# A change to a kernel

A Trainium2 kernel in raw Bass. Each change is traced through the code before it is run; then its result is given, and at the end why.

## The inputs

From the reference program:

~~~python
D_MODEL = 1024
BATCH = 1
SEQ = 2048
DEPTH = 1
DEC_BATCH = 8
DEC_SEQ = 16
PAST_LEN = 1024
CHUNK = 64
Q_BLOCK = 128
FOX_DIM = 64
FOX_HEADS = (D_MODEL // 2) // FOX_DIM
FOX_WIDTH = FOX_HEADS * FOX_DIM
GDN_DK = 128
GDN_DV = 128
GDN_HEADS = (D_MODEL // 2) // GDN_DV
GDN_QK = GDN_HEADS * GDN_DK
GDN_WIDTH = GDN_HEADS * GDN_DV
GDN_CONV_CH = 2 * GDN_QK + GDN_WIDTH
GDN_CONV = 4
MIX_WIDTH = FOX_WIDTH + GDN_WIDTH
D_FF = ((8 * D_MODEL // 3 + 127) // 128) * 128
FFN_CONV = 3
N_IN = 3 * FOX_WIDTH + FOX_HEADS + GDN_CONV_CH + 2 * GDN_HEADS + GDN_WIDTH
EPS = 1e-6
kernel_name = 'hybrid_fox_gdn_convffn_stream_step'
~~~

The reference program's inputs, by name, type and shape:

~~~text
x_prompt: float32 [1, 2048, 1024]
x_sample: float32 [8, 16, 1024]
cache_fox_k: float32 [1, 8, 1024, 8, 64]
cache_fox_v: float32 [1, 8, 1024, 8, 64]
cache_fox_logf: float32 [1, 8, 1024, 8]
state_gdn: float32 [1, 8, 4, 128, 128]
state_gdn_conv: float32 [1, 8, 3, 1536]
state_ffn_conv: float32 [1, 8, 2, 5632]
w_in: float32 [1, 1024, 3600]
b_fox_f: float32 [1, 8]
gdn_conv_w: float32 [1, 4, 1536]
gdn_a_log: float32 [1, 4]
gdn_dt_bias: float32 [1, 4]
gdn_norm_w: float32 [1, 128]
w_o: float32 [1, 1024, 1024]
norm_mix_w: float32 [1, 1024]
norm_ffn_w: float32 [1, 1024]
w_up: float32 [1, 1024, 5632]
ffn_conv_w: float32 [1, 3, 5632]
ffn_conv_b: float32 [1, 5632]
w_down: float32 [1, 2816, 1024]
norm_final_w: float32 [1024]
~~~

## The kernel

This version passes the check below. Parts that the changes do not touch are left out, as marked.

~~~python
from contextlib import ExitStack
import concourse.bass as bass
from concourse import mybir
P = 128
NEG = -1e30
EPS = 1e-6
F32 = mybir.dt.float32
F32R = mybir.dt.float32r
ALU = mybir.AluOpType
ACT = mybir.ActivationFunctionType
AX = mybir.AxisListType
BANK = 512
class Phase:
    def __init__(self, nc, name):
        self.nc, self.name, self.sems, self.stack = nc, name, [], ExitStack()
    def sb(self, name, shape, dt=F32):
        return self.stack.enter_context(self.nc.sbuf_tensor(f"{self.name}_{name}", shape, dt))
    def sem(self, name):
# ... lines 19 to 27 left out
        self.eng, self.sem, self.n = eng, sem, 0
# ... lines 29 to 32 left out
def spread(ap, shape):
    return ap.to_broadcast(list(shape))
def make_constants(nc, c, pool, step, later, upto):
    DB, DS = c["DB"], c["DS"]
    def keep(t, pattern, base, mult, fill=0.0, op=ALU.is_ge):
        step(nc.gpsimd.affine_select(out=t, in_=t, pattern=pattern, base=base, channel_multiplier=mult,
                                     compare_op=op, fill=fill))
    step(nc.gpsimd.memset(c["tri"][:], 1.0))
    keep(c["tri"][:], [[1, P]], 0, -1)
    same = c["same_stream"][:].rearrange("p (b r) -> p b r", r=DS)
# ... lines 43 to 52 left out
    step(nc.gpsimd.memset(c["after"][:], 1.0))
    keep(c["after"][:], [[-1, P]], -1, 1)
# ... lines 55 to 61 stand in the diff
        step(nc.gpsimd.memset(v[:, :, 0, :], -1.0))
        keep(v[:, :, 0, :], [[-2 * s, P // (2 * s)], [0, s]], -s, 1)
        keep(v[:, :, 0, :], [[2 * s, P // (2 * s)], [0, s]], 2 * s - 1, -1)
    v = c["level0_t"][:].rearrange("p (a h) -> p a h", h=2)
    step(nc.gpsimd.memset(c["level0_t"][:], 0.0))
# ... lines 67 to 81 left out
        self.chan_mm, self.chan_raw, self.chan_stored, self.tail_ready, self.tail_stored = (
            parts[n] for n in ("chan_mm", "chan_raw", "chan_stored", "tail_ready", "tail_stored"))
        self.chunks = parts["chunks"]
def project(nc, c, io, bank, ph):
    D, FW, FH, GC, GH, GW, CW = (c[k] for k in ("D", "FW", "FH", "GC", "GH", "GW", "CW"))
    DB, DS, SEQ, NT = c["DB"], c["DS"], c["SEQ"], c["NT"]
# ... lines 88 to 96 left out
    TOK = SEQ + P
# ... lines 98 to 104 left out
    WW = max(b - a for a, b in pieces)
    NQ = FW // P
    weights = pieces + [(ch * P, (ch + 1) * P) for ch in range(NQ)] + [(off_g + ch * P, off_g + (ch + 1) * P) for ch in range(NCH)]
    NW = len(weights)
    CK = 436
    chunks = [(n * CK, CK, False) for n in range(4)] + [(4 * CK, TOK - 4 * CK, True)]
    NK = len(chunks)
    Q = NQ * NK
# ... lines 113 to 120 left out
    rows = ph.sb("rows", [P, NB3, WW])
    GAP = 2144
    with ExitStack() as lent:
        whole, ph.stack = ph.stack, lent
        raw_h, _, raw_l = ph.sb("raw_h", [P, KD, TOK]), ph.sb("gap", [P, GAP]), ph.sb("raw_l", [P, KD, TOK])
        ph.stack = whole
    xh = ph.sb("xh", [P, KD, TOK], F32R)
    with ExitStack() as lent:
        whole, ph.stack = ph.stack, lent
# ... lines 130 to 143 left out
        ph.stack = whole
    with ExitStack() as lent:
        whole, ph.stack = ph.stack, lent
# ... lines 147 to 150 left out
        ph.stack = whole
# ... lines 152 to 163 left out
        n, at = P * KD, (p % 2) * RW
# ... lines 165 to 186 left out
    chan_stored = [ph.sem(f"chan_stored{n}") for n in range(2)]
# ... lines 188 to 198 left out
        name, at, skip = outs[p]
# ... lines 200 to 204 left out
    def conv_parts(s, n):
        _, wide, streams = chunks[n]
# ... lines 207 to 464 left out
    def step(dve, ins, done=True):
        steps[0] += 1
        ins.then_inc(dve_step, 1)
        if done:
            dve.wait_ge(dve_step, steps[0])
    def conv(dve, i, only=None):
# ... lines 471 to 474 left out
        for streams, r, a, lead in conv_parts(i % 2, n)[slice(0, 2) if only is None else slice(only, only + 1)]:
# ... lines 476 to 607 left out
        step = Step(pool, pool_step)
# ... lines 609 to 612 left out
        step(nc.gpsimd.affine_select(out=c["ident"][:], in_=c["ident"][:], pattern=[[-1, P]], base=0,
                                     channel_multiplier=1, compare_op=ALU.not_equal, fill=1.0))
# ... lines 615 to 628 left out
    return Projection(sync=sync, tensor=tensor, scalar=scalar, vector=vector, gpsimd=gpsimd, last_sync=last_sync,
                      last_tensor=last_tensor, last_scalar=last_scalar, last_vector=last_vector, chan_mm=chan_mm,
                      chan_raw=chan_raw, chan_stored=chan_stored, tail_ready=tail_ready, tail_stored=tail_stored,
                      chunks=Q + NCH * NK)
# ... lines 633 to 637 left out
        at = next(programs[n], None)
        if at is None:
            del due[n]
        else:
            due[n] = at
# ... lines 643 to 650 stand in the diff
        GH, GC, DV, DB, SEQ = (c[k] for k in ("GH", "GC", "DV", "DB", "SEQ"))
        self.GH, self.NC = GH, SEQ // P
        self.LEVELS, self.LEVELS_S = 7, 4
        assert (1 << self.LEVELS) == P and (1 << self.LEVELS_S) == c["DS"]
        self.banks = banks
        def wide(name, n=GH):
            return ph.sb("d_" + name, [P, n, P])
        def small(name, n):
            return ph.sb("d_" + name, [P, n])
# ... lines 660 to 666 left out
        self.kn, self.kb, self.qn, self.qG, self.vb, self.kbG, self.kd = (
            wide(n) for n in ("kn", "kb", "qn", "qG", "vb", "kbG", "kd"))
# ... lines 669 to 678 stand in the diff
        self.s = {n: ph.sem("d_" + n) for n in (
# ... lines 680 to 686 stand in the diff
    def levels(self, t):
        return self.LEVELS_S if self.streams(t) else self.LEVELS
# ... lines 689 to 695 stand in the diff
        return self.banks[r if r == 2 or t % 2 == 0 else 1 - r]
    def heads(self, t, r):
        return self.bank[:, self.role(t, r), :].rearrange("p (h n) -> p h n", n=P)
    def at(self, t, r, h):
        return self.bank[:, self.role(t, r), h * P:(h + 1) * P]
# ... lines 701 to 712 left out
    def sync(self, sp):
        s, io, GH, NC = self.s, self.io, self.GH, self.NC
        DV, FW, DB = (self.c[k] for k in ("DV", "FW", "DB"))
# ... lines 716 to 720 left out
        def store(t):
            sp.wait_ge(s["mix_ready"], t + 1)
# ... lines 723 to 725 left out
        sp.wait_ge(self.prj.chan_mm, self.prj.chunks)
        load_z(0)
        sp.dma_start(self.gnorm[:], io["gdn_norm_w"][0].partition_broadcast(P)).then_inc(s["small_loaded"], 16)
        for t in range(NC + 1):
            yield self.start(t) + 30.0
            if t >= 1:
                store(t - 1)
            if t < NC:
# ... lines 734 to 740 stand in the diff
        yield end + 12.0
# ... lines 742 to 752 stand in the diff
        s, c, GH = self.s, self.c, self.GH
        DB, DS = c["DB"], c["DS"]
        ident = c["ident"][:]
# ... lines 756 to 763 left out
        def decay(t):
            tri, mask = (c["tri_s"], self.r.mask_s) if self.streams(t) else (c["tri"], self.r.mask)
# ... lines 766 to 771 left out
        def gate_sums(t):
# ... lines 773 to 776 left out
            if self.streams(t):
                for b in range(DB):
                    mm = pe.matmul(out[:, (2 + b) * GH:(3 + b) * GH], spread(c["stream_rows"][:, b:b + 1], [P, P]), g,
                                   start=True, stop=True)
            mm.then_inc(s["gsum_mm"], 1)
        def pairs(t, r, lhsT, rhs, sem):
# ... lines 783 to 788 stand in the diff
            pe.wait_ge(s["nwt_ready"], t + 1)
            for h in range(GH):
                pe.matmul(self.at(t, 1, h), self.XT[:, h, :], self.vb[:, h, :], start=True, stop=False)
# ... lines 792 to 803 left out
        def both(t, r, first, second, cols, sem):
            for h in range(GH):
                pe.matmul(self.at(t, r, h), first[:, h, :], second[:, h, :], start=True, stop=False)
                for b in range(DB):
                    rows = slice(b * DS, (b + 1) * DS)
# ... lines 809 to 811 left out
        def finish_streams(t):
            end = self.last_at(t)
# ... lines 814 to 839 left out
        for t in range(self.NC + 1):
            at, late = self.start(t), self.start(t) + self.ROOTS
# ... lines 842 to 870 left out
            pe.wait_ge(s["unitT_out"], 4 * t + 2)
            pairs(t, 1, self.knT, self.kbT, "kk_mm")
            yield late + 13.0
            turn_unit(t, 2, self.qn)
            yield late + 13.6
            turn_unit(t, 0, self.qG)
# ... lines 877 to 913 stand in the diff
        s, c, nc, GH, DV = self.s, self.c, self.nc, self.GH, self.c["DV"]
        for t in range(self.NC + 1):
            at, late = self.start(t), self.start(t) + self.ROOTS
            for n, (r, j) in enumerate(((0, 1), (1, 0))):
# ... lines 918 to 933 left out
            for n, (dst, r, due) in enumerate(((self.knT, 2, 10.4), (self.kbT, 0, 11.4), (self.qnT, 2, 14.0),
                                               (self.qGT, 0, 14.8))):
# ... lines 936 to 948 stand in the diff
            nc.scalar.mul(self.nwT[:], self.heads(t, 0), -1.0).then_inc(s["nwt_ready"], 1)
            if self.streams(t):
                yield end + 6.5
                act.wait_ge(s["streamsT_mm"], 1)
                nc.scalar.copy(self.dlT[:], self.heads(t, 1)).then_inc(s["streamsT_ready"], 1)
                yield end + 15.0
                act.wait_ge(s["streamsT_mm"], 2)
                nc.scalar.copy(self.oT[:], self.heads(t, 2)).then_inc(s["streamsT_ready"], 1)
# ... lines 957 to 962 left out
    def gpsimd(self, pool, between):
        s, c, nc, GH, DV = self.s, self.c, self.nc, self.GH, self.c["DV"]
        def inverse_root(out, sums, eps, n, sem, t):
            nc.gpsimd.tensor_scalar(sums[:], sums[:], eps, None, ALU.add).then_inc(s[sem], 1)
            pool.wait_ge(s[sem], 2 * t + 1)
            nc.gpsimd.tensor_tensor(out[:], sums[:], self.half[:, 0:n], ALU.pow).then_inc(s[sem], 1)
        def weigh_z(t):
            pool.wait_ge(s["z_loaded"], 16 * t + 16)
            after(pool, s["mix_ready"], t)
            nc.gpsimd.tensor_tensor(self.zn[:], self.z[:], spread(self.gnorm[:].unsqueeze(1), [P, GH, DV]), ALU.mult) \
                .then_inc(s["zn_ready"], 1)
        def output(t):
            pool.wait_ge(s["o_sum"], t + 1)
# ... lines 976 to 982 stand in the diff
            pool.wait_ge(s["zn_ready"], t + 1)
            nc.gpsimd.tensor_tensor(self.mixed[:], self.on[:], self.zn[:], ALU.mult).then_inc(s["mix_ready"], 1)
        nc.gpsimd.memset(self.half[:], -0.5).then_inc(s["gnorm_ready"], 1)
        pool.wait_ge(s["gnorm_ready"], 1)
        for t in range(self.NC + 1):
# ... lines 988 to 991 left out
            nc.gpsimd.tensor_tensor(self.kbG[:], self.kn[:], self.per_head(self.f_bG[:]), ALU.mult) \
                .then_inc(s["pool_scaled"], 1)
            nc.gpsimd.tensor_tensor(self.kd[:], self.kn[:], self.per_head(self.ex[:, 2 * GH:3 * GH]), ALU.mult) \
                .then_inc(s["pool_scaled"], 1)
# ... lines 996 to 1009 stand in the diff
                    .then_inc(s["gnorm_ready"], 1)
                pool.wait_ge(s["gnorm_ready"], 2)
            else:
                output(t - 1)
            weigh_z(t)
        output(self.NC)
    def vector(self, dve):
# ... lines 1017 to 1023 stand in the diff
            yield at + 1.6
            dve.wait_ge(s["gsum_mm"], t + 1)
            nc.vector.tensor_copy(gs[:, 0:2 * GH], self.bank[:, self.role(t, 2), 0:2 * GH]).then_inc(s["gsum_v"], 1)
            dve.wait_ge(s["gsum_v"], 2 * t + 1)
            tt(gs[:, 2 * GH:], gs[:, GH:2 * GH], gs[:, 0:GH], ALU.subtract).then_inc(s["gsum_v"], 1)
            yield at + 3.6
            dve.wait_ge(s["decay_mm"], t + 1)
            tt(self.dx[:], self.heads(t, 2), self.per_head(gs[:, 0:GH]), ALU.subtract).then_inc(s["decay_v"], 1)
            yield at + 4.0
            dve.wait_ge(s["squares_ready"], 2 * t + 2)
            nc.vector.tensor_reduce(self.ss[:], self.sq[:], AX.X, ALU.add).then_inc(s["sumsq_ready"], 1)
# ... lines 1035 to 1045 left out
            tt(self.f_qG[:], self.f_q[:], ex[:, 0:GH], V).then_inc(s["fac_v"], 1)
            yield late + 8.4
            tt(self.kn[:], self.heads(t, 0), self.per_head(unit[:, GH:]), V).then_inc(s["scaled_ready"], 1)
            yield late + 9.2
            dve.wait_ge(s["fac_v"], 4 * t + 4)
            tt(self.kb[:], self.heads(t, 0), self.per_head(self.f_kb[:]), V).then_inc(s["scaled_ready"], 1)
            yield late + 10.0
            tt(self.qn[:], self.heads(t, 1), self.per_head(self.f_q[:]), V).then_inc(s["scaled_ready"], 1)
            yield late + 10.8
            tt(self.qG[:], self.heads(t, 1), self.per_head(self.f_qG[:]), V).then_inc(s["scaled_ready"], 1)
            yield late + 13.6
# ... lines 1057 to 1077 stand in the diff
            nc.vector.tensor_copy(self.dl[:], self.heads(t, 0 if self.streams(t) else 1)).then_inc(s["delta_ready"], 1)
            if self.streams(t):
                yield end + 9.5
                dve.wait_ge(s["ex_s_ready"], 1)
                dve.wait_ge(s["pool_scaled"], 2 * t + 2)
# ... lines 1083 to 1093 left out
                nc.vector.tensor_reduce(self.so[:], self.osq[:], AX.X, ALU.add).then_inc(s["o_sum"], 1)
        t = self.NC
        end = self.last_at(t)
        for b in range(DB):
# ... lines 1098 to 1105 left out
                                        ALU.mult).then_inc(s["kdb_ready"], 1)
            if b == 1:
# ... lines 1108 to 1114 stand in the diff
        self.nc, self.c, self.io, self.bank, self.r, self.streams, self.prj = nc, c, io, bank, r, streams, prj
        self.rows, self.keys, self.out = banks[0:2], banks[2:4], banks[4]
        FH, FD, SEQ = (c[k] for k in ("FH", "FD", "SEQ"))
        NB = SEQ // P
        self.FH, self.FD, self.NB, self.NG = FH, FD, NB, NB // 4
        self.groups = FH * self.NG
        assert 2 * FD == P and NB * FH == P and 4 * P == BANK
        tok, self.f, self.before = early
        self.ktok, self.q_raw = tok[:, 0], tok[:, 1].rearrange("p n d -> p (n d)")
        self.v = ph.sb("p_v", [P, 2, NB, FD + 1])
        self.k_hi, self.k_lo, self.q_both, self.q_hi = (ph.sb("p_" + n, [rows, 2, SEQ], F32R) for n, rows in (
            ("k_hi", P), ("k_lo", self.KM), ("q_both", P), ("q_hi", self.KM)))
# ... lines 1127 to 1130 left out
        self.top_parts = ph.sb("p_top_parts", [P, 2, 4, self.KM], F32R)
# ... lines 1132 to 1140 left out
    def blocks(self, G):
        return 4 * (G % self.NG + 1)
    def row_width(self, G, i, j):
        return (i + 1) * P if j == G % self.NG else BANK
    def set_times(self):
# ... lines 1146 to 1150 left out
        self.group_at, at = [], 34.0
        for G in range(self.groups):
            self.group_at.append(at)
            at += cost(G) / self.SPEED
        self.end = at
        starts = self.group_at + [at]
        self.key_at, self.first_key = {}, []
        for G in range(self.groups):
# ... lines 1159 to 1163 left out
        uses = [(0.0, ("c", 0)), (4.9, ("c", 1))]
        uses += [(1.0 + 1.5 * n, ("k", 0, n)) for n in range(4)]
        self.q_at = {(0, n): 7.4 + 1.2 * n for n in range(4)}
        for G in range(self.groups):
# ... lines 1168 to 1173 left out
            if g in (1, 2) and h + 1 < self.FH:
                for n in range(4):
                    part = starts[G] + (starts[G + 1] - starts[G]) * (0.1 + 0.17 * n)
                    if g == 1:
# ... lines 1178 to 1184 stand in the diff
    def load_k(self, sp, h):
        cols = slice(h * self.FD, (h + 1) * self.FD)
# ... lines 1187 to 1197 left out
    def sync(self, sp):
        s, io, FD, NB, SEQ = self.s, self.io, self.FD, self.NB, self.c["SEQ"]
# ... lines 1200 to 1209 left out
        sp.wait_ge(s["row_free"], self.use["c", 1] + 1)
        for e in range(2):
# ... lines 1212 to 1218 stand in the diff
        load_c(1)
        for G in range(self.groups):
# ... lines 1221 to 1239 left out
    def edges(self, pool, part):
        s, nc, FD = self.s, self.nc, self.FD
        def step(ins, n):
            ins.then_inc(s["edges_ready"], 1)
# ... lines 1244 to 1253 stand in the diff
            step(nc.gpsimd.memset(self.q_hi[FD:96, 1].bitcast(F32), 1.0), 7)
# ... lines 1255 to 1259 left out
    def rows_tensor(self, pe):
        s, c, NB, FD = self.s, self.c, self.NB, self.FD
        ident = c["ident"][:]
# ... lines 1263 to 1280 left out
        def logits(r, G, i, j):
            h, g = divmod(G, self.NG)
            a, wide = h % 2, self.row_width(G, i, j)
# ... lines 1284 to 1290 stand in the diff
                pe.wait_ge(s[f"crow_loaded{a}"], 16 * (h // 2) + 16)
            pe.matmul(out, self.q_both[:, a, cols], self.k_hi[:, a, keys], start=True, stop=False)
            mm = pe.matmul(out, self.q_hi[0:self.KC, a, cols], self.k_lo[0:self.KC, a, keys], start=False, stop=j < g)
# ... lines 1294 to 1308 left out
        for r, (at, tag) in enumerate(self.uses):
# ... lines 1310 to 1325 left out
        for (G, b), at in self.key_at.items():
# ... lines 1327 to 1344 left out
        for (G, b), at in self.key_at.items():
# ... lines 1346 to 1355 left out
        s, nc, FD = self.s, self.nc, self.FD
        for r, (at, tag) in enumerate(self.uses):
# ... lines 1358 to 1375 left out
        s, nc, FD = self.s, self.nc, self.FD
        for (h, n), at in self.q_at.items():
# ... lines 1378 to 1386 left out
    def q_vector(self, dve):
        s, nc, FD = self.s, self.nc, self.FD
        for (h, n), at in self.q_at.items():
            cols = slice(n * BANK, (n + 1) * BANK)
            rows = self.q_both[FD:P, h % 2, cols]
# ... lines 1392 to 1397 left out
        for (G, b), at in self.key_at.items():
# ... lines 1399 to 1409 left out
        for G in range(self.groups):
# ... lines 1411 to 1423 left out
    def vector(self, dve):
        s, nc, NB, FD = self.s, self.nc, self.NB, self.FD
        tt = nc.vector.tensor_tensor
# ... lines 1427 to 1431 left out
        def row_max(r, G, i, j):
# ... lines 1433 to 1436 left out
            nc.vector.tensor_reduce(self.low[:, G % 2, i, j:j + 1], self.row_bank(r)[:, 0:self.row_width(G, i, j)],
                                    AX.X, ALU.max).then_inc(s["row_free"], 1)
            if i == 3 and j == g:
                dve.wait_ge(s["row_free"], r + 1)
# ... lines 1441 to 1447 stand in the diff
                tt(lo, top, hi.bitcast(F32), ALU.subtract).then_inc(s["top_ready"], 1)
# ... lines 1449 to 1462 left out
        for r, (at, tag) in enumerate(self.uses):
# ... lines 1464 to 1488 left out
class Sample:
    PERIOD = 33.0
    def __init__(self, ph, nc, c, io, bank, banks, sums, tok, prj):
        self.nc, self.c, self.io, self.bank, self.sums, self.tok, self.prj = nc, c, io, bank, sums, tok, prj
        self.turned, self.logit, self.last = banks[0:2], banks[2:4], banks[4]
        FH, FD, FW, DB, DS, PAST = (c[k] for k in ("FH", "FD", "FW", "DB", "DS", "PAST"))
        self.NP, self.NK = FW // P, PAST // P
        NP, NK = self.NP, self.NK
# ... lines 1497 to 1505 left out
    def place(self, sb, prompt, lent):
        c, NP, NK = self.c, self.NP, self.NK
        FH, FD, FW, DB, DS, PAST = (c[k] for k in ("FH", "FD", "FW", "DB", "DS", "PAST"))
# ... lines 1509 to 1521 left out
        flat = lent[:].rearrange("p b h n -> p (b h n)")
# ... lines 1523 to 1525 left out
    def at(self, b):
        return self.begin + 12.0 + b * self.PERIOD
    def turned_bank(self, n):
        return self.bank[:, self.turned[n % 2], :]
    def sync(self, sp):
        s, io, DB, DS, SEQ, FD = self.s, self.io, self.c["DB"], self.c["DS"], self.c["SEQ"], self.c["FD"]
# ... lines 1532 to 1548 left out
        def store(b):
            sp.wait_ge(s["o_ready"], b + 1)
            rows = slice(SEQ + b * DS, SEQ + (b + 1) * DS)
# ... lines 1552 to 1566 left out
        for b in range(DB):
# ... lines 1568 to 1571 left out
                load_v(b + 2)
            if b >= 1:
# ... lines 1574 to 1580 stand in the diff
        sp.wait_ge(s["o_stored"], 16 * DB)
        sp.wait_ge(s["wo_loaded"], 32)
    def tensor(self, pe):
        s, c, NP, NK, DB, DS = self.s, self.c, self.NP, self.NK, self.c["DB"], self.c["DS"]
        ident, PAIR = c["ident"][:], 2 * DS
# ... lines 1586 to 1631 left out
        def values(b, part):
            a, out = b % 2, self.bank[:, self.last, 0:P]
            pairs = [(slice(p * PAIR, (p + 1) * PAIR), slice(p * P, (p + 1) * P)) for p in range(NP)]
# ... lines 1635 to 1696 left out
        s, nc, NK, DB = self.s, self.nc, self.NK, self.c["DB"]
# ... lines 1698 to 1726 left out
    def vector(self, dve):
        s, c, nc, NP, NK, DB, DS, FH, FD = (self.s, self.c, self.nc, self.NP, self.NK, self.c["DB"], self.c["DS"],
                                            self.c["FH"], self.c["FD"])
        tt, cp = nc.vector.tensor_tensor, nc.vector.tensor_copy
        PAST, ident = NK * P, c["ident"]
        def parts(b):
            a = b % 2
            for e in range(2):
                rows = self.q_heads[e * FD:(e + 1) * FD, a]
# ... lines 1736 to 1770 left out
        for e in range(2):
            rows = self.f_twice.rearrange("p n (e b h) -> p e b n h", e=2, b=DB)
# ... lines 1773 to 1810 left out
        for b in range(DB):
# ... lines 1812 to 1838 left out
            for n in (4, 6):
# ... lines 1840 to 1846 stand in the diff
    def __init__(self, ph, c):
        self.ident, self.causal, self.mask, self.mask_s, self.minus = (ph.sb("r_" + n, [P, P], F32R) for n in (
            "ident", "causal", "mask", "mask_s", "minus"))
        self.ready = ph.sem("r_ready")
def project_and_heads(nc, c, io, bank):
    ph = Phase(nc, "in")
    with ExitStack() as first:
        whole, ph.stack = ph.stack, first
        prj = project(nc, c, io, bank, ph)
        ph.stack = whole
    ph.name = "heads"
    GH, GC, FH, NB = c["GH"], c["GC"], c["FH"], c["SEQ"] // P
    sums = ph.sb("s_sums", [P, c["PAST"]], F32R)
    qkvT, gb = ph.sb("d_qkvT", [P, GC // P, P]), ph.sb("d_gb", [P, 2 * GH])
    f, before = (ph.sb("p_" + n, [P, NB, FH]) for n in ("f", "before"))
# ... lines 1862 to 1866 left out
        whole, ph.stack = ph.stack, first
        p = Prompt(ph, nc, c, io, bank, (3, 4, 5, 6, 7), r, t, (tok, f, before), prj)
        ph.stack = whole
# ... lines 1870 to 1904 left out
def mix_up_and_down(nc, c, io, bank):
    ph = Phase(nc, "ffn")
    begun = ExitStack()
    kept, ph.stack = ph.stack, begun
    D, SEQ, NT, F2, FC, DB, DS = (c[k] for k in ("D", "SEQ", "NT", "F2", "FC", "DB", "DS"))
# ... lines 1910 to 1912 left out
    TOK = SEQ + P
# ... lines 1914 to 1918 left out
    CK = 436
    chunks = [(n * CK, CK, False) for n in range(4)] + [(4 * CK, TOK - 4 * CK, True)]
    TP = SEQ - 4 * CK
    MIXED = H2 + TP
# ... lines 1923 to 1928 left out
        whole, ph.stack = ph.stack, lent
        hi_raw, lo_raw = (ph.sb(n, [P, KD, TOK]) for n in ("hi_raw", "lo_raw"))
        ph.stack = whole
    hn_hi, hn_lo = (ph.sb(n, [P, KD, TOK], F32R) for n in ("hn_hi", "hn_lo"))
    with ExitStack() as lent:
        whole, ph.stack = ph.stack, lent
# ... lines 1935 to 1945 left out
        ph.stack = whole
# ... lines 1947 to 1956 left out
    ph.stack = kept
# ... lines 1958 to 1975 left out
    blocks = [tuple(range(at, min(at + 3, NT))) for at in range(0, NT, 3)]
# ... lines 1977 to 1996 left out
    def rows(t):
# ... lines 1998 to 2032 left out
    def parts(slot, e, n):
# ... lines 2034 to 2036 left out
        streams = raw[:, slot, e, MIXED:MIXED + DB * (H2 + DS)].rearrange("p (b r) -> p b r", b=DB)
# ... lines 2038 to 2040 left out
        at = n * JB * RS if n < 8 else BANK // 2 + (n - 8) * JB * RS
# ... lines 2042 to 2648 left out
def build(nc, arg, out):
    _, SEQ, D = arg["x_prompt"].shape
    DB, DS, _ = arg["x_sample"].shape
    _, _, PAST, FH, FD = arg["cache_fox_k"].shape
    _, _, GH, DK, DV = arg["state_gdn"].shape
# ... lines 2654 to 2658 left out
    TOK = SEQ + P
# ... lines 2660 to 2675 left out
    with ExitStack() as whole:
        bank = whole.enter_context(nc.psum_tensor("bank", [P, 8, BANK], F32))
        c["eps"] = whole.enter_context(nc.sbuf_tensor("eps", [P, 1], F32))
        with ExitStack() as kept:
            c["ident"] = kept.enter_context(nc.sbuf_tensor("ident", [P, P], F32))
            with ExitStack() as constants:
                def sb(name, shape):
                    return constants.enter_context(nc.sbuf_tensor(name, shape, F32))
# ... lines 2684 to 2690 stand in the diff
                for phase in PHASES:
                    phase(nc, c, io, bank)
# ... lines 2693 to 2718 left out
~~~

## The check

Each version is built for the chip and then run in the instruction-level simulator with its race detector on. The run must end, and the outputs must be finite and agree with the reference within bounds. A version can fail by a data race, a semaphore race, a deadlock, NaN or inf, wrong values, a read of memory that it has not written, or a refusal by the build. The simulator fills memory that was never written with NaN and refuses most reads of bytes that still belong to an earlier tile.

## Change 1, to the kernel above

~~~diff
--- before.py
+++ after.py
@@ -55,7 +55,7 @@
     step(nc.gpsimd.memset(c["before_q"][:], 1.0))
     keep(c["before_q"][:], [[-DS, DB], [0, DS]], 0, 1)
     keep(c["before_q"][:], [[DS, DB], [1, DS]], 0, -1)
-    for n, m in enumerate(c["level"]):
+    for n, m in c["level"].items():
         s = 1 << n
         v = m[:].rearrange("p (a h r) -> p a h r", h=2, r=s)
         step(nc.gpsimd.memset(m[:], 0.0))
@@ -643,8 +643,11 @@
 def after(eng, sem, n):
     if n > 0:
         eng.wait_ge(sem, n)
+UP, LOW = slice(0, P // 2), slice(P // 2, P)
+Q = P // 4
+QUADS = [slice(b * Q, (b + 1) * Q) for b in range(4)]
 class Delta:
-    PERIOD = 72.0
+    PERIOD = 66.0
     ROOTS = 1.6
     def __init__(self, ph, nc, c, io, bank, banks, r, early, prj):
         self.nc, self.c, self.io, self.bank, self.r, self.prj = nc, c, io, bank, r, prj
@@ -669,10 +672,13 @@
         self.knT, self.kbT, self.qnT, self.qGT = (wide(n) for n in ("knT", "kbT", "qnT", "qGT"))
         self.LT, self.AT, self.X, self.XT, self.x0 = (wide(n) for n in ("LT", "AT", "X", "XT", "x0"))
         self.S, self.oc, self.mixed = (wide(n) for n in ("S", "oc", "mixed"))
+        self.LT_q, self.X_q, self.XT_q = (ph.sb("d_" + n, [P, GH, Q]) for n in ("LT_q", "X_q", "XT_q"))
         self.wn, self.nwT, self.dl = self.kb, self.qn, self.kn
         self.dec, self.osq, self.on = self.dx, self.dx, self.x0
         self.so, self.ro, self.half = small("so", GH), small("ro", GH), small("half", 2 * GH)
         self.S_s = ph.sb("d_S_s", [P, DB, GH, DV])
+        flat = self.S_s[:].rearrange("p b h n -> p (b h n)")
+        self.masks = flat[:, flat.shape[1] - 6 * Q:].rearrange("p (n j) -> p n j", j=Q)
         self.ex_s = ph.sb("d_ex_s", [P, DB, GH])
         self.dlT, self.oT = self.qn, self.qG
         self.kd_b = self.sq[:].rearrange("p (a h) n -> p a h n", a=2)
@@ -680,7 +686,7 @@
             "qkv_loaded gb_loaded z_loaded small_loaded state_loaded tok_turned gsum_mm decay_mm unitT_mm unitT_out "
             "kk_mm x0_mm w_mm y_mm xt_mm wt_mm nwt_ready delta_mm delta_ready o_mm s_mm state_ready o_scaled "
             "gsum_v decay_v decay_ready squares_ready sumsq_ready unit_ready ex_ready fac_v scaled_ready lt_ready "
-            "x_ready w_ready xt0_ready xt_ready xt_last o_sq o_sum o_unit pool_scaled pool_x0 zn_ready mix_ready gnorm_ready "
+            "x_ready w_ready xt0_ready xt_ready xt_last o_sq o_sum o_unit pool_scaled x0_step zn_ready mix_ready gnorm_ready "
             "mix_stored ex_s_ready streamsT_mm streamsT_ready kdb_ready sb_mm sb_ready s_stored o_out").split()}
     def streams(self, t):
         return t == self.NC
@@ -689,7 +695,13 @@
     def start(self, t):
         return t * self.PERIOD
     def level_at(self, t, n):
-        return self.start(t) + 18.0 + self.ROOTS + (n - 1) * 6.0
+        if self.streams(t):
+            return self.start(t) + 18.0 + self.ROOTS + (n - 1) * 6.0
+        return self.start(t) + 17.0 + self.ROOTS + (n - 1) * 4.5 + (1.0 if n == 7 else 0.0)
+    def quads(self, t, r, rows=slice(0, P)):
+        return self.bank[rows, self.role(t, r), 0:self.GH * Q].rearrange("p (h n) -> p h n", n=Q)
+    def quad(self, t, r, rows, h):
+        return self.bank[rows, self.role(t, r), h * Q:(h + 1) * Q]
     def last_at(self, t):
         return self.level_at(t, self.levels(t))
     def role(self, t, r):
@@ -734,7 +746,9 @@
                 self.load_tokens(sp, t + 1)
                 self.load_gates(sp, t + 1)
                 load_z(t + 1)
-            if t == NC - 2:
+            if t == NC - 1:
+                yield self.start(t) + 52.0
+                sp.wait_ge(s["xt_last"], NC)
                 sp.dma_start(self.S_s[:].rearrange("p b h n -> p (b h) n"),
                              io["state_gdn"][0].rearrange("b h k n -> k (b h) n")).then_inc(s["state_loaded"], 16)
         end = self.last_at(NC)
@@ -742,11 +756,12 @@
         sp.wait_ge(s["state_ready"], GH * (NC + 1))
         sp.dma_start(io["S_p"].rearrange("h k n -> k h n"), self.S[:]).then_inc(s["s_stored"], 16)
         for b in range(DB):
-            yield end + 20.5 + 3.0 * b
+            yield end + 19.0 + 3.0 * b
             sp.wait_ge(s["sb_ready"], GH * (b + 1))
             sp.dma_start(io["S_s"][b].rearrange("h k n -> k h n"), self.S_s[:, b]).then_inc(s["s_stored"], 16)
             if b == min(4, DB - 1):
                 store(NC)
+        yield end + 90.0
         sp.wait_ge(s["s_stored"], 16 * (1 + DB))
         sp.wait_ge(s["mix_stored"], 16 * (NC + 1))
     def tensor(self, pe):
@@ -783,6 +798,81 @@
             for h in range(GH):
                 mm = pe.matmul(self.at(t, r, h), lhsT[:, h, :], rhs[:, h, :], start=True, stop=True)
             mm.then_inc(s[sem], 1)
+        def blocks(t, r, lhsT, rhs, sem):
+            for h in range(GH):
+                for rows in QUADS:
+                    mm = pe.matmul(self.quad(t, r, rows, h), lhsT[rows, h, 0:Q], rhs[rows, h, 0:Q], start=(h == 0), stop=(h == GH - 1))
+            mm.then_inc(s[sem], 1)
+        def levels(t):
+            n6, (q0, q1, q2, q3) = (self.LEVELS - 1) * t, QUADS
+            for n in range(1, 5):
+                l = self.level_at(t, n)
+                yield l + 1.0
+                pe.wait_ge(s["x_ready"], n6 + n)
+                blocks(t, 1, self.LT_q, self.X_q, "w_mm")
+                yield l + 2.8
+                pe.wait_ge(s["w_ready"], n6 + n)
+                if n == 1:
+                    pe.wait_ge(s["lt_ready"], 2 * t + 2)
+                blocks(t, 2, self.XT_q, self.wn, "y_mm")
+            l = self.level_at(t, 5)
+            yield l + 1.0
+            pe.wait_ge(s["x_ready"], n6 + 5)
+            for h in range(GH):
+                for rows, out in ((q0, q1), (q2, q3)):
+                    mm = pe.matmul(self.quad(t, 1, out, h), self.LT[rows, h, out], self.X_q[rows, h, :], start=(h == 0), stop=(h == GH - 1))
+            mm.then_inc(s["w_mm"], 1)
+            yield l + 2.8
+            pe.wait_ge(s["w_ready"], n6 + 5)
+            for h in range(GH):
+                pe.matmul(self.quad(t, 2, q1, h), self.XT_q[q1, h, :], self.wn[q1, h, 0:Q], start=(h == 0), stop=(h == GH - 1))
+                pe.matmul(self.quad(t, 2, q0, h), self.wn[q1, h, 0:Q], self.XT_q[q1, h, :], start=(h == 0), stop=(h == GH - 1))
+                mm = pe.matmul(self.quad(t, 2, q2, h), self.wn[q3, h, 0:Q], self.XT_q[q3, h, :], start=(h == 0), stop=(h == GH - 1))
+            mm.then_inc(s["y_mm"], 1)
+            l = self.level_at(t, 6)
+            yield l + 1.0
+            pe.wait_ge(s["x_ready"], n6 + 6)
+            pe.wait_ge(s["xt_ready"], 2 * t + 1)
+            for h in range(GH):
+                mm = pe.matmul(self.at(t, 1, h)[LOW, UP], self.LT[UP, h, LOW], self.X[UP, h, UP], start=True, stop=True)
+            mm.then_inc(s["w_mm"], 1)
+            yield l + 3.2
+            pe.wait_ge(s["w_ready"], n6 + 6)
+            pe.wait_ge(s["xt_ready"], 2 * t + 2)
+            pe.wait_ge(s["xt0_ready"], t + 1)
+            for h in range(GH):
+                mm = pe.matmul(self.at(t, 2, h)[UP, LOW], self.wn[LOW, h, UP], self.XT[LOW, h, LOW], start=True, stop=True)
+            mm.then_inc(s["y_mm"], 1)
+        def levels_streams(t):
+            n6 = (self.LEVELS - 1) * t
+            yield self.start(t) + self.ROOTS + 17.6
+            pe.wait_ge(s["lt_ready"], 2 * t + 1)
+            pe.wait_ge(s["xt0_ready"], t + 1)
+            for h in range(GH):
+                mm = pe.transpose(self.at(t, 1, h), self.XT[:, h, :], ident)
+            mm.then_inc(s["x0_mm"], 1)
+            for n in range(1, self.LEVELS_S):
+                l = self.level_at(t, n)
+                yield l + 1.0
+                pe.wait_ge(s["x_ready"], n6 + n)
+                pairs(t, 1, self.LT, self.X, "w_mm")
+                if n >= 2:
+                    yield l + 1.3
+                    if n == 2:
+                        pe.wait_ge(s["unitT_out"], 4 * t + 4)
+                    for h in range(GH):
+                        mm = pe.transpose(self.at(t, 0, h), self.X[:, h, :], ident)
+                    mm.then_inc(s["xt_mm"], 1)
+                yield l + 3.6
+                pe.wait_ge(s["w_ready"], n6 + n)
+                if n == 1:
+                    pe.wait_ge(s["lt_ready"], 2 * t + 2)
+                else:
+                    pe.wait_ge(s["xt_ready"], 2 * t + n - 1)
+                if n < self.LEVELS_S - 1:
+                    pairs(t, 2, self.XT, self.wn, "y_mm")
+                else:
+                    pairs(t, 2, self.wn, self.XT, "y_mm")
         def finish(t):
             end = self.last_at(t)
             yield end + 3.0
@@ -877,37 +967,11 @@
             yield late + 16.0
             pe.wait_ge(s["unitT_out"], 4 * t + 3)
             pairs(t, 2, self.knT, self.qnT, "kk_mm")
-            yield late + 17.6
-            pe.wait_ge(s["lt_ready"], 2 * t + 1)
-            pe.wait_ge(s["xt0_ready"], t + 1)
-            for h in range(GH):
-                mm = pe.transpose(self.at(t, 1, h), self.XT[:, h, :], ident)
-            mm.then_inc(s["x0_mm"], 1)
-            for n in range(1, self.levels(t)):
-                l = self.level_at(t, n)
-                yield l + 1.0
-                pe.wait_ge(s["x_ready"], (self.LEVELS - 1) * t + n)
-                pairs(t, 1, self.LT, self.X, "w_mm")
-                if n >= 2:
-                    yield l + 1.3
-                    if n == 2:
-                        pe.wait_ge(s["unitT_out"], 4 * t + 4)
-                    for h in range(GH):
-                        mm = pe.transpose(self.at(t, 0, h), self.X[:, h, :], ident)
-                    mm.then_inc(s["xt_mm"], 1)
-                yield l + 3.6
-                pe.wait_ge(s["w_ready"], (self.LEVELS - 1) * t + n)
-                if n == 1:
-                    pe.wait_ge(s["lt_ready"], 2 * t + 2)
-                else:
-                    pe.wait_ge(s["xt_ready"], (self.LEVELS - 2) * t + n - 1)
-                if n < self.levels(t) - 1:
-                    pairs(t, 2, self.XT, self.wn, "y_mm")
-                else:
-                    pairs(t, 2, self.wn, self.XT, "y_mm")
+            yield from (levels_streams(t) if self.streams(t) else levels(t))
             yield self.last_at(t) + 0.8
             pe.wait_ge(s["xt_last"], t + 1)
             pe.wait_ge(s["pool_scaled"], 2 * t + 2)
+            pe.wait_ge(s["unitT_out"], 4 * t + 4)
             pairs(t, 0, self.kbG, self.XT, "wt_mm")
             yield from (finish_streams(t) if self.streams(t) else finish(t))
     def scalar(self, act):
@@ -936,13 +1000,27 @@
                 yield late + due
                 act.wait_ge(s["unitT_mm"], 4 * t + (n + 1))
                 nc.scalar.copy(dst[:], self.heads(t, r)).then_inc(s["unitT_out"], 1)
-            yield late + 18.6
-            act.wait_ge(s["x0_mm"], t + 1)
-            nc.scalar.copy(self.X[:], self.heads(t, 1)).then_inc(s["x_ready"], 1)
-            for n in range(2, self.levels(t)):
-                yield self.level_at(t, n) + 2.6
-                act.wait_ge(s["xt_mm"], (self.LEVELS - 2) * t + n - 1)
-                nc.scalar.copy(self.XT[:], self.heads(t, 0)).then_inc(s["xt_ready"], 1)
+            if self.streams(t):
+                yield late + 18.6
+                act.wait_ge(s["x0_mm"], 1)
+                nc.scalar.copy(self.X[:], self.heads(t, 1)).then_inc(s["x_ready"], 1)
+                for n in range(2, self.LEVELS_S):
+                    yield self.level_at(t, n) + 2.6
+                    act.wait_ge(s["xt_mm"], n - 1)
+                    nc.scalar.copy(self.XT[:], self.heads(t, 0)).then_inc(s["xt_ready"], 1)
+            else:
+                q0, q1, q2, q3 = QUADS
+                yield self.level_at(t, 5) + 1.2
+                act.wait_ge(s["x_ready"], (self.LEVELS - 1) * t + 5)
+                nc.scalar.copy(self.X[q0, :, q0], self.X_q[q0])
+                nc.scalar.copy(self.X[q1, :, q1], self.X_q[q1]).then_inc(s["xt_ready"], 1)
+                for rows in QUADS:
+                    copied = nc.scalar.copy(self.XT[rows, :, rows], self.XT_q[rows])
+                copied.then_inc(s["xt0_ready"], 1)
+                yield self.level_at(t, 5) + 4.0
+                act.wait_ge(s["y_mm"], (self.LEVELS - 1) * t + 5)
+                nc.scalar.copy(self.XT[q0, :, q1], self.quads(t, 2, q0))
+                nc.scalar.copy(self.XT[q2, :, q3], self.quads(t, 2, q2)).then_inc(s["xt_ready"], 1)
             end = self.last_at(t)
             yield end + 2.0
             act.wait_ge(s["wt_mm"], t + 1)
@@ -976,7 +1054,8 @@
             inverse_root(self.ro, self.so, EPS * DV, GH, "o_unit", t)
             pool.wait_ge(s["o_unit"], 2 * t + 2)
             after(pool, s["mix_ready"], t)
-            pool.wait_ge(s["xt0_ready"], min(t + 2, self.NC + 1))
+            if t >= self.NC - 1:
+                pool.wait_ge(s["xt0_ready"], self.NC + 1)
             nc.gpsimd.tensor_tensor(self.on[:], self.oc[:], self.per_head(self.ro[:]), ALU.mult).then_inc(s["o_scaled"], 1)
             pool.wait_ge(s["o_scaled"], t + 1)
             after(pool, s["mix_stored"], 16 * t)
@@ -996,14 +1075,15 @@
             if t == 0:
                 pool.wait_ge(s["pool_scaled"], 2)
                 between[0]()
-            pool.wait_ge(s["lt_ready"], 2 * t + 1)
-            nc.gpsimd.tensor_tensor(self.x0[:], self.LT[:], spread(c["level0_t"][:].unsqueeze(1), [P, GH, P]), ALU.mult) \
-                .then_inc(s["pool_x0"], 1)
-            pool.wait_ge(s["pool_x0"], t + 1)
-            nc.gpsimd.tensor_tensor(self.XT[:], self.x0[:], spread(c["ident"][:].unsqueeze(1), [P, GH, P]), ALU.add) \
-                .then_inc(s["xt0_ready"], 1)
+            if self.streams(t):
+                pool.wait_ge(s["lt_ready"], 2 * t + 1)
+                after(pool, s["mix_ready"], t - 1)
+                nc.gpsimd.tensor_tensor(self.x0[:], self.LT[:], spread(c["level0_t"][:].unsqueeze(1), [P, GH, P]), ALU.mult) \
+                    .then_inc(s["x0_step"], 1)
+                pool.wait_ge(s["x0_step"], 7 * t + 1)
+                nc.gpsimd.tensor_tensor(self.XT[:], self.x0[:], spread(c["ident"][:].unsqueeze(1), [P, GH, P]), ALU.add) \
+                    .then_inc(s["xt0_ready"], 1)
             if t == 0:
-                pool.wait_ge(s["xt0_ready"], 1)
                 between[1]()
                 pool.wait_ge(s["small_loaded"], 16)
                 nc.gpsimd.tensor_scalar(self.gnorm[:], self.gnorm[:], float(DV) ** 0.5, None, ALU.mult) \
@@ -1017,7 +1097,70 @@
         s, c, nc, GH, DB = self.s, self.c, self.nc, self.GH, self.c["DB"]
         tt, V = nc.vector.tensor_tensor, ALU.mult
         gs, ex, unit, gb = self.gs, self.ex, self.unit, self.gb
+        def mask(n):
+            return spread(self.masks[:, n, :].unsqueeze(1), [P, GH, Q])
+        def first_blocks(t):
+            if t == 0:
+                for sem in self.prj.chan_stored:
+                    dve.wait_ge(sem, 16 * (self.prj.chunks // 2))
+                for n, m in enumerate((c["level0_t"], *(c["level"][n] for n in range(1, 5)), c["ident"])):
+                    nc.vector.tensor_reduce(self.masks[:, n, :], m[:].rearrange("p (b j) -> p j b", j=Q), AX.X, ALU.add)
+            dve.wait_ge(s["lt_ready"], 2 * t + 1)
+            for rows in QUADS:
+                copied = nc.vector.tensor_copy(self.LT_q[rows], self.LT[rows, :, rows])
+            copied.then_inc(s["x0_step"], 1)
+            dve.wait_ge(s["x0_step"], 7 * t + 1)
+            tt(self.XT_q[:], self.LT_q[:], mask(0), V).then_inc(s["x0_step"], 1)
+            dve.wait_ge(s["x0_step"], 7 * t + 2)
+            tt(self.XT_q[:], self.XT_q[:], mask(5), ALU.add).then_inc(s["x0_step"], 1)
+            dve.wait_ge(s["x0_step"], 7 * t + 3)
+            nc.vector.transpose(self.X_q[:].rearrange("p h n -> p (h n)"), self.XT_q[:].rearrange("p h n -> p (h n)")) \
+                .then_inc(s["x_ready"], 1)
+        def levels(t):
+            n6, (q0, q1, q2, q3) = (self.LEVELS - 1) * t, QUADS
+            for n in range(1, 5):
+                l = self.level_at(t, n)
+                yield l + 2.0
+                dve.wait_ge(s["w_mm"], n6 + n)
+                tt(self.wn[:, :, 0:Q], self.quads(t, 1), mask(n), V).then_inc(s["w_ready"], 1)
+                yield l + 3.8
+                dve.wait_ge(s["y_mm"], n6 + n)
+                tt(self.X_q[:], self.quads(t, 2), self.X_q[:], ALU.add).then_inc(s["x0_step"], 1)
+                dve.wait_ge(s["x0_step"], 7 * t + 3 + n)
+                nc.vector.transpose(self.XT_q[:].rearrange("p h n -> p (h n)"), self.X_q[:].rearrange("p h n -> p (h n)")) \
+                    .then_inc(s["x_ready"], 1)
+            l = self.level_at(t, 5)
+            yield l + 2.0
+            dve.wait_ge(s["w_mm"], n6 + 5)
+            nc.vector.tensor_scalar(self.wn[q1, :, 0:Q], self.quads(t, 1, q1), -1.0, None, V)
+            nc.vector.tensor_scalar(self.wn[q3, :, 0:Q], self.quads(t, 1, q3), -1.0, None, V).then_inc(s["w_ready"], 1)
+            yield l + 3.8
+            dve.wait_ge(s["y_mm"], n6 + 5)
+            nc.vector.tensor_copy(self.X[q1, :, q0], self.quads(t, 2, q1)).then_inc(s["x_ready"], 1)
+            l = self.level_at(t, 6)
+            yield l + 2.2
+            dve.wait_ge(s["w_mm"], n6 + 6)
+            nc.vector.tensor_scalar(self.wn[LOW, :, UP], self.heads(t, 1)[LOW, :, UP], -1.0, None, V).then_inc(s["w_ready"], 1)
+            yield l + 4.4
+            dve.wait_ge(s["y_mm"], n6 + 6)
+            nc.vector.tensor_copy(self.XT[UP, :, LOW], self.heads(t, 2)[UP, :, LOW]).then_inc(s["xt_last"], 1)
+        def levels_streams(t):
+            n6 = (self.LEVELS - 1) * t
+            for n in range(1, self.LEVELS_S):
+                l = self.level_at(t, n)
+                yield l + 2.2
+                dve.wait_ge(s["w_mm"], n6 + n)
+                tt(self.wn[:], self.heads(t, 1), spread(c["level"][n][:].unsqueeze(1), [P, GH, P]), V) \
+                    .then_inc(s["w_ready"], 1)
+                yield l + 4.8
+                dve.wait_ge(s["y_mm"], n6 + n)
+                if n < self.LEVELS_S - 1:
+                    tt(self.X[:], self.heads(t, 2), self.X[:], ALU.add).then_inc(s["x_ready"], 1)
+                else:
+                    tt(self.XT[:], self.heads(t, 2), self.XT[:], ALU.add).then_inc(s["xt_last"], 1)
         yield -1.0
+        nc.vector.memset(self.X[:], 0.0)
+        nc.vector.memset(self.XT[:], 0.0)
         nc.vector.memset(self.S[:], 0.0).then_inc(s["state_ready"], GH)
         for t in range(self.NC + 1):
             at, late = self.start(t), self.start(t) + self.ROOTS
@@ -1057,21 +1200,12 @@
             dve.wait_ge(s["decay_ready"], t + 1)
             dve.wait_ge(s["kk_mm"], 2 * t + 1)
             tt(self.LT[:], self.heads(t, 1), self.dec[:], V).then_inc(s["lt_ready"], 1)
+            if not self.streams(t):
+                first_blocks(t)
             yield late + 17.0
             dve.wait_ge(s["kk_mm"], 2 * t + 2)
             tt(self.AT[:], self.heads(t, 2), self.dec[:], V).then_inc(s["lt_ready"], 1)
-            for n in range(1, self.levels(t)):
-                l = self.level_at(t, n)
-                yield l + 2.2
-                dve.wait_ge(s["w_mm"], (self.LEVELS - 1) * t + n)
-                tt(self.wn[:], self.heads(t, 1), spread(c["level"][n][:].unsqueeze(1), [P, GH, P]), V) \
-                    .then_inc(s["w_ready"], 1)
-                yield l + 4.8
-                dve.wait_ge(s["y_mm"], (self.LEVELS - 1) * t + n)
-                if n < self.levels(t) - 1:
-                    tt(self.X[:], self.heads(t, 2), self.X[:], ALU.add).then_inc(s["x_ready"], 1)
-                else:
-                    tt(self.XT[:], self.heads(t, 2), self.XT[:], ALU.add).then_inc(s["xt_last"], 1)
+            yield from (levels_streams(t) if self.streams(t) else levels(t))
             end = self.last_at(t)
             yield end + (9.0 if self.streams(t) else 4.6)
             dve.wait_ge(s["delta_mm"], t + 1)
@@ -1108,7 +1242,7 @@
                 dve.wait_ge(s["o_sq"], t + 1)
                 nc.vector.tensor_reduce(self.so[:], self.osq[:], AX.X, ALU.add).then_inc(s["o_sum"], 1)
 class Prompt:
-    SPEED = 0.62
+    SPEED = 0.68
     LEAD = 9.5
     KC, KM = 66, 98
     def __init__(self, ph, nc, c, io, bank, banks, r, streams, early, prj):
@@ -1178,7 +1312,9 @@
                         uses.append((part, ("k", h + 1, n)))
                     else:
                         self.q_at[h + 1, n] = part
-        self.uses = sorted(uses)
+        self.uses = []
+        for at, tag in sorted(uses):
+            self.uses.append((max(at, self.uses[-2][0] + 1.8) if len(self.uses) >= 2 else at, tag))
         self.use = {tag: n for n, (_, tag) in enumerate(self.uses)}
     def row_bank(self, r):
         return self.bank[:, self.rows[r % 2], :]
@@ -1212,7 +1348,7 @@
             sp.dma_start(io["c_rows"][e].rearrange("h (n t) -> (h n) t", t=P), self.c_rows[:, e].bitcast(F32)) \
                 .then_inc(s["c_stored"], 16)
         sp.wait_ge(s["c_stored"], 32)
-        sp.wait_ge(s["edges_ready"], 3)
+        sp.wait_ge(s["edges_ready"], 2)
         load_c(0)
         yield 32.0
         sp.wait_ge(s["edges_ready"], 7)
@@ -1244,10 +1380,10 @@
             pool.wait_ge(s["edges_ready"], n)
         if part == 0:
             step(nc.gpsimd.memset(self.v[:, :, :, FD], 1.0), 1)
-            step(nc.gpsimd.memset(self.top_parts[:].bitcast(F32), 0.0), 2)
-            step(nc.gpsimd.memset(self.k_lo[FD:96, 0].bitcast(F32), 0.0), 3)
-            step(nc.gpsimd.memset(self.q_hi[FD:96, 0].bitcast(F32), 1.0), 4)
+            step(nc.gpsimd.memset(self.k_lo[FD:96, 0].bitcast(F32), 0.0), 2)
+            step(nc.gpsimd.memset(self.q_hi[FD:96, 0].bitcast(F32), 1.0), 3)
         elif part == 1:
+            step(nc.gpsimd.memset(self.top_parts[:].bitcast(F32), 0.0), 4)
             step(nc.gpsimd.memset(self.k_lo[96:98].bitcast(F32), 1.0), 5)
         else:
             step(nc.gpsimd.memset(self.k_lo[FD:96, 1].bitcast(F32), 0.0), 6)
@@ -1284,7 +1420,7 @@
             cols, keys = slice((4 * g + i) * P, (4 * g + i + 1) * P), slice(j * BANK, j * BANK + wide)
             out = self.row_bank(r)[:, 0:wide]
             if G in (0, self.NG) and i == 0:
-                pe.wait_ge(s["edges_ready"], 7 if G else 4)
+                pe.wait_ge(s["edges_ready"], 7 if G else 3)
             if g == 0 and i == 0:
                 pe.wait_ge(s["row_free"], self.use["k", h, 3] + 1)
                 pe.wait_ge(s["q_ready"], 4 * h + 4)
@@ -1441,7 +1577,7 @@
                 top, hi, lo = self.top[:, G % 2, :], self.top_parts[:, G % 2, :, 96], self.top_parts[:, G % 2, :, 97]
                 nc.vector.tensor_reduce(top, self.low[:, G % 2, :, 0:g + 1], AX.X, ALU.max).then_inc(s["top_step"], 1)
                 if G == 0:
-                    dve.wait_ge(s["edges_ready"], 2)
+                    dve.wait_ge(s["edges_ready"], 4)
                 dve.wait_ge(s["top_step"], 2 * G + 1)
                 nc.vector.tensor_copy(hi, top).then_inc(s["top_step"], 1)
                 dve.wait_ge(s["top_step"], 2 * G + 2)
@@ -1574,7 +1710,7 @@
                 yield self.at(b) + 29.0
                 store(b - 1)
             if b >= DB - 3 and b + 1 < DB:
-                yield self.at(b) + 35.0
+                yield self.at(b) + 37.0
                 load_wo(b - (DB - 3))
         yield self.at(DB) + 20.0
         store(DB - 1)
@@ -1840,7 +1976,7 @@
                 if b + 1 < DB:
                     yield self.kt_due(b + 1, n)
                     k_out(b + 1, n)
-        yield self.at(DB) + 15.0
+        yield self.at(DB) + 25.2
         dve.wait_ge(s["inv_ready"], DB)
         out(DB - 1)
 class Rounded:
@@ -2684,7 +2820,7 @@
                 for n in ("ones", "tri", "tri_s", "same_stream", "causal", "after", "decay_mask", "decay_mask_s",
                           "level0_t"):
                     c[n] = sb(n, [P, P])
-                c["level"] = [sb(f"level{n}", [P, P]) for n in range(7)]
+                c["level"] = {n: sb(f"level{n}", [P, P]) for n in range(1, 5)}
                 c["stream_rows"] = sb("stream_rows", [P, DB])
                 c["before_q"] = sb("before_q", [P, DB, DS])
                 c["later_in_stream"], c["causal_s"] = sb("later_in_stream", [P, DS]), sb("causal_s", [P, DS])
~~~

### Trace

1. Hunks in order.
   - `c["level"]` becomes a dict over 1..4.
   - Delta's PERIOD goes 72 to 66. `UP/LOW/QUADS` with Q=32 are new.
   - New SBUF `LT_q, X_q, XT_q` [128,4,32]. `masks` is a view of the last 6*32 floats of `S_s`.
   - `pool_x0` is replaced by `x0_step`. Level times change, and `quads/quad` view columns 0:128 of a bank.
   - The `S_s` load moves to t=NC-1 behind `xt_last`.
   - PE, ACT and DVE each split into a block path (t<NC) and a streams path; Pool keeps its x0 and XT work for streams only.
   - X and XT are zeroed by DVE at the start.
   - Prompt: edges steps are reordered, `uses` is spaced. Sample: two times move.

2. Level dict. `for n, m in c["level"].items()` keeps `s = 1 << n` for n=1..4. The printed readers are `levels_streams`, with n=1..3, and the mask build, with 1..4. Keys 0, 5 and 6 have no printed reader. Constants lose 3*512 B and Delta gains 3*512 B, so the sum is unchanged.

3. Mask view. Does summing over b keep the right columns? Levels up to s=16, `level0_t` and `ident` are non-zero only inside the row's own 32-column block, so `"p (b j) -> p j b"` reduced over b gives that block. Six masks occupy 768 B of `S_s`. Writes come after `chan_stored` reaches 16*(80//2)=640 on each parity (Q=20, NCH*NK=60). The last read is level 4 of t=NC-1. The DMA over them waits `xt_last >= NC`, which DVE raises after those reads.

4. Count `x0_step`. Per t: copy 1, product 2, add 3, levels 1..4 give 4..7. The waits 7t+1, +2, +3 and 7t+3+n match for t=0 (1,2,3,4..7) and t=1 (8,9,10,11..14). In streams, Pool waits 7*NC+1 after its own increment. Could Pool's increment mix with DVE's? Pool first waits `lt_ready` 2*NC+1, raised by DVE after its waits on all seven, so they are ordered.

5. Count the others. `x_ready`: transpose 1, levels 1..4 give 2..5, level 5 gives 6, so n6=6t holds. In streams ACT raises 6NC+1 and DVE 6NC+2 and 6NC+3; PE asks up to 6NC+3. `w_mm`, `w_ready` and `y_mm` get six each. `xt_ready`: two per t from ACT; streams asks 2NC+1 and 2NC+2, supplied by n=2,3. `xt_mm` and `x0_mm` now count only streams, and ACT waits n-1 and 1. `xt0_ready` gets one per t from ACT, then Pool's. DVE's `lt_ready` 2NC+1 follows its wait on the last block's `y_mm`, whose producer waited `xt0_ready` NC, so the handover is ordered.

6. Small blocks. `quad(t, r, rows, h)` takes lhsT, rhs and output in one quadrant, K=M=32, N=32. `start=(h == 0)` clears bank × quadrant once per quadrant. Heads 1..3 then write disjoint columns with clear bits, so they overwrite. The Trainium skill's PSUM page gives exactly this: `first_mm` only on the first matmul in a bank × quadrant. Different row tiles share a bank but land in different quadrants; the measured collision there is per bank × quadrant.

7. Math of levels 1..4. w = LT_q^T X_q = L X, masked with -1; y = XT_q^T wn = X wn; X_q += y; then the 32×32 block transpose. The Vector page says the transpose works in 32×32 blocks, which fits (h n) columns. Initial XT_q = LT_q*level0_t + ident, X_q its transpose.

8. Level 5. w goes q0→q1 and q2→q3; `wn` is made on q1 and q3 only. Outputs: q1 = X(q1)·wn, q0 = wn(q1)^T·XT_q(q1), q2 = wn(q3)^T·XT_q(q3). DVE copies q1; ACT copies q0 and q2. Is that a bank conflict? The engines read different quadrants of the bank, which the PSUM page measured as clean.

9. Level 6. w[LOW,UP] = LT[UP,LOW]^T X[UP,UP]. X there needs q0q0 and q1q1 (ACT, `xt_ready` 2t+1), q1q0 (DVE, `x_ready` n6+6), and q0q1 zero from the memset, which nothing else writes before streams. y[UP,LOW] = wn^T XT[LOW,LOW]: q2q2 and q3q3 under `xt0_ready` t+1, q2q3 under `xt_ready` 2t+2, q3q2 zero. The bank role 2 overwrite is after ACT's reads (same `xt_ready`) and DVE's q1 read. XT[UP,LOW] is overwritten each t, so no stale block remains.

10. Cross-trip reuse. X_q and XT_q at t+1 are written by DVE after `y_mm` n6+6, whose matmuls waited on both ACT copies. ACT's next write of XT waits `x_ready`, behind DVE's wait on `kk_mm` of t+1, and TensorE matmuls complete in order, so `wt_mm` and the vb products have read it. `wn` aliases kb, whose transposes precede `kk_mm`.

11. Waits removed with the old block. `unitT_out` 4t+4 guarded role 0 before the first X transpose; it now stands before `wt_mm`, the next role 0 write. Pool's x0 shares memory with `on`: `after(pool, s["mix_ready"], t - 1)` at t=NC covers output(NC-2), and output(NC-1) is later on Pool and waits `xt0_ready` NC+1. Ordinary trips no longer use x0.

12. The memsets `self.X` and `self.XT` come at yield -1.0 with no wait of their own. Are those bytes free of the projection? The S memset stands beside them in the passing code, and S is allocated shortly after X and XT, but what DVE has waited for by then and the exact addresses are in omitted lines. By rough size X, XT and S fall inside the same large projection operand. This stays open but plausible.

13. Unmarked neighbours: three LT_q copies and six reductions carry no increment, with the last copy's `x0_step` waited. Vector's queue is strict FIFO and the wait follows a later instruction's completion, so these are covered.

14. Edges. Steps are v 1, k_lo 2, q_hi 3, top_parts 4, k_lo rows 5. `load_c(0)` needs k_lo: 2. First logits need 3. The `top_parts` write waits 4. `between[1]()` loses the `lt_ready` and `xt0_ready` waits; its bytes' former owner is not printed, a second open place.

15. `uses` spacing: early times 0, 1.0, 2.5, 4.0, 4.9, 5.8 keep sorted order and all engines index the same list. Later interleavings against key and q programs are in omitted lines. Final sync waits move late behind `end + 90.0`, harmless to counts.

16. Every printed count and bank handover closes. The riskiest access is the early zeroing of X and XT over projection memory, with the earlier Pool memset next; level 6's new reads close by `xt_ready` 2t+2 and `xt0_ready`. A pass is forecast, with a data race as the main alternative.

Verdict before the run: it passes the check (chance of passing: 73 in 100).

### Result

The version passed the check. It also gave the right result on a Trainium2 chip.

## Why change 1 passed

A near version failed with a data race:

~~~text
RaceCondition: Serialization hazard (Pool instruction with Q7 core 2 reading SBUF partitions 32-47 then Pool instruction with Q7 core 0 reading SBUF partitions 32-47): the earlier instruction is Pool instruction #108 and engine Pool is only synchronized with Pool instructions through #107 when the current instruction issues; two Q7 cores both reading, or both writing, the same 16 SBUF partitions at the same time can corrupt data and hang the Pool engine (seen on trn2 hardware). Make the Pool engine wait for the earlier instruction's completion before it issues the current one.
Earlier instruction:
[cut]
~~~

From that version to this one:

~~~diff
--- before.py
+++ after.py
@@ -1015,4 +1015,7 @@
                 nc.scalar.copy(self.X[q0, :, q0], self.X_q[q0])
                 nc.scalar.copy(self.X[q1, :, q1], self.X_q[q1]).then_inc(s["xt_ready"], 1)
+                for rows in QUADS:
+                    copied = nc.scalar.copy(self.XT[rows, :, rows], self.XT_q[rows])
+                copied.then_inc(s["xt0_ready"], 1)
                 yield self.level_at(t, 5) + 4.0
                 act.wait_ge(s["y_mm"], (self.LEVELS - 1) * t + 5)
@@ -1090,9 +1093,4 @@
                 output(t - 1)
             weigh_z(t)
-            if not self.streams(t):
-                pool.wait_ge(s["x_ready"], (self.LEVELS - 1) * t + 5)
-                for rows in QUADS:
-                    copied = nc.gpsimd.tensor_copy(self.XT[rows, :, rows], self.XT_q[rows])
-                copied.then_inc(s["xt0_ready"], 1)
         output(self.NC)
     def vector(self, dve):
@@ -1315,5 +1313,7 @@
                     else:
                         self.q_at[h + 1, n] = part
-        self.uses = sorted(uses)
+        self.uses = []
+        for at, tag in sorted(uses):
+            self.uses.append((max(at, self.uses[-2][0] + 1.8) if len(self.uses) >= 2 else at, tag))
         self.use = {tag: n for n, (_, tag) in enumerate(self.uses)}
     def row_bank(self, r):
~~~

The easiest place to break is the assembly of the four diagonal 32×32 blocks of `XT`. Here ScalarE does it: `copied = nc.scalar.copy(self.XT[rows, :, rows], self.XT_q[rows])`, after its wait on `x_ready` for level 5, and `copied.then_inc(s["xt0_ready"], 1)` releases TensorE's level 6.

The near version did the same copies on Pool, straight after `weigh_z(t)`, whose full-height `tensor_tensor` only increments `zn_ready`. The wait between them, on `x_ready`, says nothing about that instruction. Pool cores are counted from the operand's start partition. Core 2 therefore reads partitions 32-47 in the full-height instruction, and core 0 reads them in the copy that starts at 32. That is the message's pair of cores. Pool was synchronized only through #107, so #108 is likely the `weigh_z` multiply. The rule comes from the message; the GPSIMD page adds that consecutive Pool instructions are no barrier between cores.

The simulator accepted the printed Pool memsets that start at partition 64 or 96. Within parts 0 and 1 of `edges` each of them follows another step, and every step waits for its own increment. The first memset of the last part starts at partition 64, and what Pool has waited for before that part is not printed. The `self.uses` spacing has no link to this message.

The trace in hindsight. The forecast was right, but no step decided the real risk. Steps 5 and 9 confirm that ScalarE's `xt0_ready` feeds level 6; none asks why the copies are not on Pool or examines Pool operands that start above partition 0. Step 14 lists the edge memsets without that check, which closes from each step's own wait for parts 0 and 1.

The recounts hold: 80 chunks give 640 per parity, `x0_step` is seven per trip, `x_ready` is six, and the use times are 0, 1.0, 2.5, 4.0, 4.9, 5.8. Step 12 rested on a guess from rough sizes, and steps 14 and 15 left doubts on omitted lines. The simulator pass settles all three for the checker; the right chip result agrees with it.

To carry over. When partition-sliced copies are put on Pool, count the Q7 cores from each operand's start partition and check that Pool has waited for the completion of a preceding full-height Pool instruction. A wait on another engine's semaphore does not cover it unless that increment depends on the Pool instruction.
